# A change to a kernel

A Trainium2 kernel in raw Bass. Each change is traced through the code before it is run; then its result is given, and at the end why.

## The inputs

From the reference program:

~~~python
D_MODEL = 1024
BATCH = 1
SEQ = 512
DEPTH = 2
DEC_BATCH = 8
DEC_SEQ = 8
PAST_LEN = 2048
PAGE_SIZE = 128
D_MIX = D_MODEL
RET_HEADS = 4
RET_DK = D_MIX // 2 // RET_HEADS
RET_DV = RET_DK
RET_WIDTH = RET_HEADS * RET_DV
RET_CHUNK = 128
MLA_HEADS = 4
MLA_NOPE = 128
MLA_ROPE = 64
MLA_DV = (D_MIX - RET_WIDTH) // MLA_HEADS
MLA_WIDTH = MLA_HEADS * MLA_DV
Q_RANK = 384
KV_RANK = 256
MLA_SCALE = (MLA_NOPE + MLA_ROPE) ** -0.5
ATTN_BLOCK = 128
ROPE_BASE = 10000.0
EPS = 1e-6
GN_EPS = 1e-5
NEG_INF = -1e30
IN_COLS = 2 * RET_HEADS * RET_DK + 2 * RET_WIDTH + Q_RANK + KV_RANK + MLA_ROPE + MLA_WIDTH
kernel_name = "hymba_retention_mla_decode_step"
_drawn_inputs = setup_inputs
def setup_inputs(seed: int = 0) -> dict:
    key = jax.random.key(seed)
    ks = jax.random.split(key, 24)
    f32 = jnp.float32
    n_pages = PAST_LEN // PAGE_SIZE
    n_used = DEC_BATCH * n_pages
    n_pool = n_used + n_used // 4
    def nrm(k, shape, scale):
        return jax.random.normal(k, shape, f32) * scale
    def gain(k, n):
        return 1.0 + 0.02 * jax.random.normal(k, (DEPTH, n), f32)
    page_table = jax.random.permutation(ks[0], n_pool)[:n_used].reshape(DEC_BATCH, n_pages).astype(jnp.int32)
    return {
        "x_prompt": nrm(ks[1], (BATCH, SEQ, D_MODEL), 1.0),
        "x_sample": nrm(ks[2], (DEC_BATCH, DEC_SEQ, D_MODEL), 1.0),
        "cache_ckv": nrm(ks[3], (DEPTH, n_pool, PAGE_SIZE, KV_RANK), 1.0),
        "cache_kpe": nrm(ks[4], (DEPTH, n_pool, PAGE_SIZE, MLA_ROPE), 1.0),
        "state_ret": nrm(ks[5], (DEPTH, DEC_BATCH, RET_HEADS, RET_DK, RET_DV), 0.5),
        "page_table": page_table,
        "norm_w": gain(ks[6], D_MODEL),
        "w_in": nrm(ks[7], (DEPTH, D_MODEL, IN_COLS), D_MODEL ** -0.5),
        "q_a_norm_w": gain(ks[8], Q_RANK),
        "w_qb": nrm(ks[9], (DEPTH, Q_RANK, MLA_HEADS * (MLA_NOPE + MLA_ROPE)), Q_RANK ** -0.5),
        "qn_w": gain(ks[10], MLA_NOPE),
        "qp_w": gain(ks[11], MLA_ROPE),
        "kv_a_norm_w": gain(ks[12], KV_RANK),
        "kp_w": gain(ks[13], MLA_ROPE),
        "w_kb": nrm(ks[14], (DEPTH, KV_RANK, MLA_HEADS * MLA_NOPE), KV_RANK ** -0.5),
        "kn_w": gain(ks[15], MLA_NOPE),
        "w_vb": nrm(ks[16], (DEPTH, KV_RANK, MLA_HEADS * MLA_DV), KV_RANK ** -0.5),
        "ret_gn_w": gain(ks[17], RET_WIDTH),
        "w_out": nrm(ks[18], (DEPTH, D_MIX, D_MODEL), D_MIX ** -0.5),
    }
def setup_inputs(seed=0):
    import zlib
    import numpy as np
    out = dict(_drawn_inputs(seed))
    spreads = {}
    factors = {'cache_ckv': 2.788,
     'cache_kpe': 5.388,
     'q_a_norm_w': 8.0,
     'qn_w': 8.0,
     'qp_w': 8.0,
     'kv_a_norm_w': 2.865,
     'kp_w': 2.754,
     'kn_w': 8.0,
     'ret_gn_w': 4.887}
    for name, (base, spread) in spreads.items():
        noise = np.random.default_rng([zlib.crc32(name.encode()), seed]).standard_normal(out[name].shape)
        drawn = base * np.exp(spread * noise) if base else spread * noise
        out[name] = __import__('jax').numpy.asarray(drawn.astype(out[name].dtype))
    for name, factor in factors.items():
        out[name] = (out[name] * factor).astype(out[name].dtype)
    return out
~~~

## The kernel

This version passes the check below. Parts that the changes do not touch are left out, as marked.

~~~python
import numpy as np
import concourse.bass as bass
from concourse import mybir
from concourse.alu_op_type import AluOpType as ALU
FP32 = mybir.dt.float32
FP32R = mybir.dt.float32r
INT32 = mybir.dt.int32
ACT = mybir.ActivationFunctionType
AX = mybir.AxisListType
P = 128
DEPTH, D, SEQ = 2, 1024, 512
NB, NT = 8, 8
PAGE, NPAGE, POOL = 128, 16, 160
H, DK = 4, 128
ROPE, QR, KVR = 64, 384, 256
TILES = SEQ // P + 1
S_TILE = TILES - 1
ST = NB * NT
TOK = SEQ + ST
DC = D // P
KC = KVR // P
QC = QR // P
HW = H * DK
C_K, C_V, C_GR, C_QL = HW, 2 * HW, 3 * HW, 4 * HW
C_C = C_QL + QR
C_KPE = C_C + KVR
C_GA = C_KPE + ROPE
# ... lines 28 to 30 left out
GW = COLS // NG
# ... lines 32 to 34 left out
PAIRS = NPAGE // 2
HALF = NPAGE // 2
QUARTERS = 4
QPAGES = NPAGE // QUARTERS
KT = NPAGE + 1
HQ = H * NT
# ... lines 41 to 54 left out
    place = np.stack([p, p % NT], 1).astype(np.float64) + 1.0
# ... lines 56 to 76 left out
    at, place_of, cols = 0, {}, []
# ... lines 78 to 84 left out
def build(nc, x_prompt, x_sample, cache_ckv, cache_kpe, state_ret, page_table, norm_w, w_in, q_a_norm_w,
# ... lines 86 to 88 left out
    def place(name, shape, dt=FP32, at=base):
        n = 4 * int(np.prod(shape[1:]))
        tensor = nc.alloc_sbuf_tensor_at(name, shape, dt, offset=at[0])
        at[0] += (n + 31) // 32 * 32
        return tensor
# ... lines 94 to 98 left out
    ident, ones, neg_half = const_view("ident"), const_view("ones"), const_view("neg_half")
# ... lines 100 to 113 left out
    wq_hi = place("wq_hi", [P, KC, HQ + HW + HQ], FP32R)
    wq_lo = place("wq_lo", [P, KC, HQ + HW + HQ], FP32R)
# ... lines 116 to 123 left out
    KP_AT = S0_AT - 4 * NPAGE * ROPE
    HT_AT = END - 2 * 4 * DC * SEQ
    at = [HT_AT]
    hT_lo = place("hT_lo", [P, DC, SEQ], FP32R, at)
    hT_hi = place("hT_hi", [P, DC, SEQ], FP32R, at)
    at = [A0]
# ... lines 130 to 141 left out
    at = [NORM_AT]
# ... lines 143 to 149 left out
    at = [A0]
    QT_AT = at[0]
    qt32 = place("qt32", [P, KC, NB, H, NT], FP32, at)
    qt_hi = place("qt_hi", [P, KC, NB, H, NT], FP32R, at)
    qt_lo = place("qt_lo", [P, KC, NB, H, NT], FP32R, at)
    qp_s = place("qp_s", [P, NB, 2, H, NT], FP32, at)
    s_new = place("s_new", [P, NB, H, NT], FP32, at)
    AM_AT = at[0]
    olat = place("olat", [P, KC, H, ST], FP32, at)
# ... lines 159 to 163 left out
    gate = place("gate", [P, 2, HW], FP32, at)
    kpe_t = nc.alloc_sbuf_tensor_at("kpe_t", [P, 2, TILES, ROPE], FP32, offset=GATE_AT)
    assert RAW_AT <= D0 and GATE_AT + 4 * 2 * TILES * ROPE <= W0_AT
    gate_r = nc.alloc_sbuf_tensor_at("gate_r", [P, 2, HW], FP32, offset=NORM_AT)
    V = place("V", [P, TILES - 1, HW], FP32, at)
# ... lines 169 to 184 stand in the diff
    assert HT_AT <= S_AT and at[0] <= HT_AT + 4 * DC * N0
    on = place("on", [P, HW], FP32, at)
    read = nc.alloc_sbuf_tensor_at("read", [P, 2, HW], FP32, offset=S_AT)
    kn = place("kn", [P, H, DK], FP32, at)
# ... lines 189 to 192 left out
    def rope_t(t):
        a, b = (0, 1) if t % 2 == 0 else (2, 3)
        n = rows(t)
        return [z[0:n, i, COLS - 2 * HW:COLS].rearrange("p (h a k) -> p h a k", h=2 * H, a=2) for i in (a, b)]
# ... lines 197 to 199 left out
    at = [QT_AT]
# ... lines 201 to 203 left out
    at = [D0]
    assert NPAGE * KVR <= H * NB * DK
    ckv = [nc.alloc_sbuf_tensor_at("ckv0", [P, NPAGE, KVR], FP32, offset=S0_AT),
           place("ckv1", [P, NPAGE, KVR], FP32, at)]
    kp = [nc.alloc_sbuf_tensor_at("kp0", [P, NPAGE, ROPE], FP32, offset=KP_AT),
# ... lines 209 to 218 left out
    at = [W1_AT]
    cT_hi = place("cT_hi", [P, 2, 2 * KC, P], FP32R, at)
    cT_lo = place("cT_lo", [P, 2, 2 * KC, P], FP32R, at)
# ... lines 222 to 224 left out
    kpT = place("kpT", [P, 2, P], FP32, at)
    assert at[0] <= W_END, (at[0], W_END)
    at = [W_END]
# ... lines 228 to 231 left out
    ps = nc.alloc_psum_tensor("ps", [P, 8, 512], FP32)
    layer_sems = []
    def sem(name, per_layer=True):
        s = nc.alloc_semaphore(name)
        if per_layer:
            layer_sems.append(s)
        return s
    NBLK = H * S_TILE
# ... lines 240 to 250 left out
    N_PAIR = NB * PAIRS
    W_PAR = (None, 1, 0)
# ... lines 253 to 255 left out
    engines = ("tensor", "scalar", "vector", "gpsimd")
    fresh = sem("layer_counts_cleared", False)
    ident_in, const_in, pages_in = sem("identity_in", False), sem("const_in", False), sem("pages_in", False)
    x_in = [sem(f"x_in{t}", False) for t in range(TILES)]
    norm_in, wsmall_in, xold_in, s0_in, wout0_in, wout1_in = (sem(n) for n in
# ... lines 261 to 267 stand in the diff
        ("x_squared", "x_inv_root", "x_normed", "x_turned", "x_hi_kept", "x_lo_kept"))
    w_hi_ok, w_lo_ok, z_in_psum, z_kept = (sem(n) for n in
        ("w_hi_ready", "w_lo_ready", "z_in_psum", "z_kept"))
    pads_ok = sem("pads_zero")
    lat_sq, lat_rs, lat_ok, gr_tanh, gr_ok, gate_tanh, gate_ok = (sem(n) for n in
        ("latents_squared", "latents_inv_root", "latents_ready", "ret_gates_tanh", "ret_gates_ready",
         "gates_tanh", "gates_ready"))
    lat_turned, lat_kept, q_ps, q_sq, q_ss, qn_rs, qp_rs, qp_scaled, qp_ok, q_ok, q_turned, qp_turned, q_kept, qp_kept = (sem(n) for n in
        ("latents_turned", "latents_kept", "q_in_psum", "q_squared", "q_summed", "qn_inv_root", "qp_inv_root",
         "qp_scaled", "qp_ready", "qn_ready", "qn_turned", "qp_turned", "qn_kept", "qp_kept"))
    v_ps, k_ps, k_sq, k_ss, k_rs, k_ok, k_turned, k_kept, v_kept = (sem(n) for n in
        ("v_in_psum", "k_in_psum", "k_squared", "k_summed", "k_inv_root", "k_normed", "k_turned", "k_kept", "v_kept"))
    wkbT_ps, wkbT_kept, absorb_ps, absorb_kept, snew_ps, wkb_hi_ok, qkn_ok = (sem(n) for n in
        ("wkbT_in_psum", "wkbT_kept", "absorbed_in_psum", "absorbed_kept", "new_scores_in_psum",
         "wkb_hi_ready", "qkn_ready"))
    rope2, rope_mix, roped, r_turned, r_kept, a_ps, a_ok, o_ps, kvs_ps, s_ok, r_mean, r_rs, r_norm, y_ret = (
        sem(n) for n in
# ... lines 285 to 287 left out
    qs_ps, qs_kept, vm_ok, up_ps, up_ok, up_scaled = (sem(n) for n in
        ("step_read_in_psum", "step_read_kept", "step_v_masked", "step_update_in_psum",
         "step_state_added", "step_state_scaled"))
    sc_ps, sc_max, p_ok, pT_ps, pT_kept, po_ps, po_ok = (sem(n) for n in
        ("attn_scores_in_psum", "attn_max_ready", "attn_probs_ready", "attn_probs_turned",
         "attn_probs_kept", "attn_out_in_psum", "attn_y_ready"))
    c_turned, c_hi_ok, c_lo_ok, kp_turned, kpT_ok, kk_ps, kk_sq, kk_kept, kk_ss, kk_rs = (sem(n) for n in
        ("page_latents_turned", "page_hi_kept", "page_lo_kept", "page_kpe_turned", "page_kpe_kept",
         "page_keys_in_psum", "page_keys_squared", "page_scores_kept", "page_keys_summed", "page_inv_root"))
    qs_ok, rp_ps, rp_kept, ds_ok, m1_ok, m1_turned, m2_ok, mb_ps, sh_ok, pr_ok = (sem(n) for n in
        ("sequence_queries_beside_w", "rotary_scores_in_psum", "rotary_scores_kept", "half_scores_ready",
         "max_over_tiles", "max_turned", "max_diagonal", "max_spread", "scores_shifted", "probs_ready"))
    den_ok, den_ps, pv_ps, pv_all, on_ok, ot_ps, pv_ok = (sem(n) for n in
        ("denominators_summed", "denominators_turned", "latents_attended_a_quarter", "latents_attended", "latents_divided",
         "attended_turned", "attended_kept"))
    dy_ps = sem("decode_v_in_psum")
# ... lines 304 to 310 stand in the diff
                    y_ready, y_turned, y_hi, y_lo, out_ps, x_new, out_s_moved] + raw_in + page_in
# ... lines 312 to 321 stand in the diff
        return z[0:rows(t), t, c0:c0 + n]
    @block.sync
    def _(sp):
        yp_t = y_prompt[0].rearrange("(t p) d -> p t d", p=P)
# ... lines 326 to 328 left out
        def spread(dst, src, l, n, done):
            row = src[l:l + 1, :] if isinstance(l, int) else src[bass.ds(l, 1), :]
            sp.dma_start(dst, row.to_broadcast((P, n))).then_inc(done, 16)
        def load_norm(l):
            spread(norm_b[:, :], norm_w, l, D, norm_in)
# ... lines 334 to 336 left out
        def load_small(l):
# ... lines 338 to 342 left out
            for n, w in enumerate((qn_w, kn_w)):
                row = w[l:l + 1, :] if isinstance(l, int) else w[bass.ds(l, 1), :]
                sp.dma_start(qk_w[:, n:n + 1], row.rearrange("l (p o) -> (l p) o", o=1)).then_inc(wsmall_in, 16)
            for dst, w in ((wqb, w_qb), (wkb, w_kb), (wvb, w_vb)):
                sp.dma_start(dst[:, :, :], w.rearrange("l (c p) n -> l p c n", p=P)[l]).then_inc(wsmall_in, 16)
        def load_x(t):
            src = x_sample.rearrange("b t d -> (b t) d") if t == S_TILE else x_prompt[0, t * P:(t + 1) * P, :]
            sp.dma_start(zc(t, 0, D), src).then_inc(x_in[t], 16)
# ... lines 351 to 362 left out
        for L in range(DEPTH):
            for g in range(1, NG):
                for k in range(4):
                    sp.wait_ge(w_lo_ok, N_W * L + g * 4 + (k - 3))
# ... lines 367 to 373 left out
            sp.dma_start(ckv_p[L:L + 1, 0, :, :].rearrange("l (t p) k -> p (l t) k", p=P),
                           z[:, 0:S_TILE, C_C:C_C + KVR]).then_inc(out_done, 16)
            sp.dma_start(kpe_p[L:L + 1, 0, :, :].rearrange("l (t p) k -> p (l t) k", p=P),
                           kpe[:, 0:S_TILE, :]).then_inc(out_done, 16)
            sp.dma_start(ckv_s[L:L + 1, :, :, :].rearrange("l b t k -> (l b t) k"),
                           zc(S_TILE, C_C, KVR)).then_inc(out_done, 16)
            sp.dma_start(kpe_s[L:L + 1, :, :, :].rearrange("l b t k -> (l b t) k"),
                           kpe[0:ST, S_TILE, :]).then_inc(out_done, 16)
            for h in range(H):
                sp.wait_ge(up_scaled, h + 1)
                sp.dma_start(ret_s[L:L + 1, :, h, :, :].rearrange("l b k e -> k (l b) e"),
                             S0[:, h, :, :]).then_inc(out_done, 16)
# ... lines 386 to 391 left out
            def load_seq(seq, b, wait, quarters=range(QUARTERS)):
                for k in quarters:
                    numbers = [load_page(seq, b, k * QPAGES + n) for n in range(QPAGES)]
                    if wait is not None:
                        sp.wait_ge(pv_ps, (wait + L * NB) * QUARTERS + (k + 1))
                    for n, v in enumerate(numbers):
                        sp.dma_start(kp[b][:, k * QPAGES + n, :], kpe_rows[bass.ds(v, 1), :, :]
                                     .rearrange("l p k -> (l p) k")).then_inc(page_in[QUARTERS * b + k], 16)
                        sp.dma_start(ckv[b][:, k * QPAGES + n, :], ckv_rows[bass.ds(v, 1), :, :]
                                     .rearrange("l p k -> (l p) k")).then_inc(page_in[QUARTERS * b + k], 16)
            sp.wait_ge(out_done, 16 * OUTS * (L + 1))
            sp.wait_ge(absorb_ps, 1)
            load_seq(0, 0, None)
# ... lines 405 to 419 stand in the diff
            old_s = ys_t if L else x_sample.rearrange("b t d -> (b t) d")
            sp.dma_start(z[:, 0:S_TILE, 0:D], old_p).then_inc(xold_in, 16)
# ... lines 422 to 427 stand in the diff
            sp.wait_ge(dy_ps, L + 1)
            n = OG[3] - OG[2]
            for k in range(4):
                sp.dma_start(raw[:, k, :, 0:n], w_out_t[L][:, 2 * k:2 * k + 2, OG[2]:OG[3]]).then_inc(raw_in[k], 16)
            def store(g):
                cols = slice(OG[g], OG[g + 1])
                sp.wait_ge(x_new, N_OUT * L + NTH[g, S_TILE])
                sp.dma_start(yp_t[:, :, cols], z[:, 0:S_TILE, cols]).then_inc(x_out, 16)
                sp.dma_start(ys_t[:, cols], z[0:ST, S_TILE, cols]).then_inc(x_out, 16)
            if L + 1 < DEPTH:
# ... lines 438 to 441 left out
                for k in range(4):
                    sp.wait_ge(w_lo_ok, N_W * L + 4 * (NG + 2) + k + 1)
# ... lines 444 to 448 left out
        sp.wait_ge(x_out, 16 * X_OUTS * DEPTH)
    @block.tensor
    def _(pe):
# ... lines 452 to 456 left out
        def tile_products(out, t, w_h, w_l, chunks=range(DC), w0=None):
            for c in chunks:
                if w0 is not None and c % 2 == 0:
                    pe.wait_ge(w_lo_ok, w0 + c // 2 + 1)
# ... lines 461 to 468 left out
        for L in range(DEPTH):
# ... lines 470 to 499 left out
            for g in range(1, NG):
                pe.wait_ge(w_lo_ok, N_W * L + g * 4 + 4)
# ... lines 502 to 626 left out
            def step_update(h):
                pe.wait_ge(vm_ok, h + 1)
                pe.wait_ge(r_norm, 1)
# ... lines 630 to 636 left out
            def ret_out(k):
# ... lines 638 to 642 left out
                if k >= 2:
                    pe.wait_ge(s_ok, k - 1)
# ... lines 645 to 659 left out
            def scores(n):
# ... lines 661 to 668 left out
                if n >= 2:
                    pe.wait_ge(po_ok, n - 1)
# ... lines 671 to 674 left out
            def turn_probs(n):
# ... lines 676 to 682 left out
                for j in range(i + 1):
                    m = pe.transpose(ps[:, 5, j * P:(j + 1) * P], pr[:, n % 2, j * P:(j + 1) * P], ident)
                m.then_inc(pT_ps, 1)
            def attend(n):
                i, h = divmod(n, H)
                pe.wait_ge(pT_kept, n + 1)
                if h == 0:
                    pe.wait_ge(v_kept, i + 1)
                for j in range(i + 1):
# ... lines 692 to 697 stand in the diff
            q_project(0)
            ret_turn(0)
            v_project(0)
            ret_scores(0)
# ... lines 702 to 789 left out
            attend(12)
            ret_out(S_TILE)
            scores(14)
            attend(13)
# ... lines 794 to 818 stand in the diff
                par = q % 2
                if q == 0:
                    pe.wait_ge(qs_ok, seq + 1)
                pe.wait_ge(c_lo_ok, n + 1)
# ... lines 823 to 828 stand in the diff
                            for side in range(2):
                                w0 = b * HQ + side * CUT
                                m = pe.matmul(ps[:, 1 + 2 * j + side, 0:CUT], x, w[:, c, w0:w0 + CUT],
                                              start=c == 0 and k == 0, stop=c == KC - 1 and k == 2)
                    m.then_inc(kk_ps, 1)
            def pair_rotary(n, seq, b, q, first):
                par = q % 2
                if not (first and q == 0):
                    pe.wait_ge(rp_kept, n)
                pe.wait_ge(kpT_ok, n + 1)
                pe.matmul(ps[:, 6, 0:2 * HQ], kpT[:, par, :],
                          qp_s[:, bass.ds(seq - S1, 1), :, :, :].rearrange("p b j h q -> p (b j h q)"),
                          start=True, stop=True).then_inc(rp_ps, 1)
            O_MT, O_MB, O_PV, O_DEN, O_T = 0, P, P + HQ, P + HQ + KVR, P + HQ + KVR + 1
            def tail_max_turn(s):
                pe.wait_ge(m1_ok, s + 1)
                pe.transpose(ps[:, 7, O_MT:O_MT + P], m1[:, :], ident).then_inc(m1_turned, 1)
# ... lines 846 to 867 left out
            def tail_turn(s):
                pe.wait_ge(on_ok, s + 1)
                for c in range(KC):
                    o = P + HQ + KVR + 16 + c * HQ
                    m = pe.matmul(ps[:, 7, o:o + HQ], on_s[:, c * P:(c + 1) * P], fold, start=True, stop=True)
                m.then_inc(ot_ps, 1)
            def sequence(seq, b, use, next_use, first, last):
# ... lines 875 to 883 stand in the diff
                    if q == 2 and not first:
                        tail_max_turn(seq - 1)
                    pair_keys(n, seq, b, q, first, (1,))
                    pair_rotary(n, seq, b, q, first)
                    if not first:
                        if q == 2:
                            tail_max_spread(seq - 1)
                        if q == 4:
                            tail_attend(seq - 1, 1 - b)
                        if q == 5:
                            tail_den(seq - 1)
                        if q == 6:
                            tail_turn(seq - 1)
            def y_turn(t):
# ... lines 898 to 900 left out
                for half in range(2):
                    u = 2 * t + half
                    if u == 0:
                        pe.wait_ge(c_lo_ok, N_PAIR * (L + 1))
                    elif u == 1:
                        pe.wait_ge(kpT_ok, N_PAIR * (L + 1))
                    else:
                        pe.wait_ge(y_lo, N_Y * L + u - 1)
                    c0 = C_GA if half else C_GR
# ... lines 910 to 920 left out
            def out_begin(g, t):
                if g == 0:
                    if t == 0:
                        pe.wait_ge(w_lo_ok, N_W * L + 4 * (NG + 1))
# ... lines 925 to 931 left out
                else:
                    if t == 0:
                        pe.wait_ge(w_lo_ok, N_W * L + 4 * (NG + g + 1))
# ... lines 935 to 941 left out
            def decoded_values():
                pe.wait_ge(pv_ok, NB * (L + 1))
                for h in range(H):
                    for c in range(KC):
# ... lines 946 to 952 stand in the diff
                sequence(i * 2 + S1, 0, i + 1, i + 1, False, False)
            last = S1 + NB - 1
            sequence(last, 1, NB // 2, None, False, True)
# ... lines 956 to 979 left out
            if L + 1 < DEPTH:
                pe.wait_ge(fresh, L + 1)
# ... lines 982 to 984 left out
    def _(act):
        def keep_hi(t, banks, turned, n0, kept, scale):
            n = rows(t)
            for half in range(2):
# ... lines 989 to 991 left out
                act.activation(hT_s[:, cs, 0:ST] if t == S_TILE else hT_hi[:, cs, t * P:t * P + n],
                               ps[:, banks[u % len(banks)], :].rearrange("p (c n) -> p c n", c=4)[:, :, 0:n],
                               ACT.Copy, scale=scale).then_inc(kept, 1)
        act.wait_ge(cleared, 1)
        for L in range(DEPTH):
            def square_x(t):
# ... lines 998 to 1002 left out
                act.drain()
                act.sem_inc(x_sq, 1)
            def keep_x_hi(t):
                keep_hi(t, X_BANKS, x_turned, 0, x_hi, 1.0)
            def split(g, chunks=range(4)):
                for k in chunks:
# ... lines 1009 to 1013 left out
                    act.activation(w_hi[(g + L) % 2][:, 2 * k:2 * k + 2, :], raw[:, k, :, :], ACT.Copy)\
                        .then_inc(w_hi_ok, 1)
# ... lines 1016 to 1124 left out
            def keep_qp(t):
                n = rows(t)
                act.wait_ge(qp_turned, t + 1)
                src = ps[0:ROPE, 2, :].rearrange("p (h n) -> p h n", h=H)[:, :, 0:n]
# ... lines 1129 to 1247 left out
            ret_keep(S_TILE)
            keep_q(S_TILE)
            keep_qp(S_TILE)
            keep_probs(12)
# ... lines 1252 to 1263 stand in the diff
                if not first:
                    act.wait_ge(rp_ps, n - 1)
                act.activation(cT_hi[:, par, :, :].rearrange("p a n -> p (a n)"), ps[:, 0, :], ACT.Copy)\
                    .then_inc(c_hi_ok, 1)
                act.wait_ge(kp_turned, n + 1)
                act.activation(kpT[:, par, :], ps[:, 5, 0:P], ACT.Copy).then_inc(kpT_ok, 1)
            def square_pair(n, seq, b, q, first):
                CUT = (HQ + HW) // 2
                if not first:
                    act.wait_ge(kk_ss, n - 1)
                for j in range(2):
# ... lines 1275 to 1277 left out
                    src = ps[:, 1 + 2 * j, 0:HQ] if b == 0 else ps[:, 2 + 2 * j, CUT - HQ:CUT]
                    act.activation(nope[:, b, 2 * q + j, :], src, ACT.Copy).then_inc(kk_kept, 1)
                act.wait_ge(rp_ps, n + 1)
                act.activation(rot[:, b, 2 * q:2 * q + 2, :].rearrange("p n c -> p (n c)"), ps[:, 6, 0:2 * HQ],
                               ACT.Copy).then_inc(rp_kept, 1)
# ... lines 1283 to 1285 left out
            def split_out(g, chunks=range(4)):
                n = OG[g + 1] - OG[g]
                for k in chunks:
                    if k == 0 and g == 0:
                        act.wait_ge(wout0_in, 16 * 4 * (L + 1))
                    if k == 0 and g == 1:
                        act.wait_ge(wout1_in, 16 * 4 * (L + 1))
                        act.wait_ge(ds_ok, 2 * NB * (L + 1))
# ... lines 1294 to 1297 left out
                    src = (wout0[:, k, :, :], wout1[:, k, :, :], raw[:, k, :, 0:n])[g]
                    dst = w0_hi if g == 0 else w_hi[W_PAR[g]]
                    act.activation(dst[:, 2 * k:2 * k + 2, 0:n], src, ACT.Copy).then_inc(w_hi_ok, 1)
            def move_out(g, L):
# ... lines 1302 to 1305 left out
                act.activation(out_s[:, 0:n_cols], ps[ST:P, BANK[S_TILE], 0:n_cols], ACT.Copy).then_inc(out_s_moved, 1)
            def keep_y_hi(t):
                keep_hi(t, Y_BANKS, y_turned, N_Y * L, y_hi, 0.5)
            def sequence(seq, b, first, last):
                for q in range(PAIRS):
                    n = seq * PAIRS + q
                    if q + 1 < PAIRS or not last:
                        keep_pair(n + 1, (q + 1) % PAIRS, first and q == 0)
                    if q == 0 and not first:
                        act.wait_ge(ds_ok, seq * 2 - 1)
                    if last and q + 1 == PAIRS:
                        keep_y_hi(0)
                    square_pair(n, seq, b, q, first and q < 2)
                    if q == 3 and not first:
                        tail_exp(seq - 1, 1 - b)
                    if first and q == 7:
# ... lines 1322 to 1328 stand in the diff
                sequence(i * 2 + S1, 0, False, False)
            last = S1 + NB - 1
            sequence(last, 1, False, True)
            keep_y_hi(1)
# ... lines 1333 to 1340 left out
            if L + 1 == DEPTH:
                move_out(2, L)
    @block.vector
    def _(dve):
        def keep_lo(t, banks, turned, hi, n0, kept, scale):
            n = rows(t)
            for half in range(2):
# ... lines 1348 to 1353 left out
                dve.scalar_tensor_tensor(
                    out=lo_t, in0=ps[:, banks[u % len(banks)], :].rearrange("p (c n) -> p c n", c=4)[:, :, 0:n],
                    scalar=scale, in1=hi_t.bitcast(FP32), op0=ALU.mult, op1=ALU.subtract).then_inc(kept, 1)
        dve.memset(stat[:, :], 0.0)
        dve.drain()
        dve.sem_inc(cleared, 2)
        dve.memset(z[ST:P, S_TILE, :], 0.0)
        for L in range(DEPTH):
# ... lines 1362 to 1366 left out
            def split(g, chunks=range(4)):
                w = (g + L) % 2
                for k in chunks:
                    dve.wait_ge(w_hi_ok, N_W * L + 4 * g + k + 1)
                    dve.tensor_tensor(w_lo[w][:, 2 * k:2 * k + 2, :], raw[:, k, :, :],
                                      w_hi[w][:, 2 * k:2 * k + 2, :].bitcast(FP32), ALU.subtract)\
                        .then_inc(w_lo_ok, 1)
            def keep_x_lo(t):
                keep_lo(t, X_BANKS, x_turned, x_hi, 0, x_lo, 1.0)
            def keep_z(g, tiles=range(TILES)):
                for t in tiles:
                    n = rows(t)
                    dve.wait_ge(z_in_psum, TILES * g + t + 1)
                    dst = z[0:n, t, g * GW:(g + 1) * GW]
                    if t == S_TILE:
                        dve.wait_ge(z_s_moved, g + 1)
                        dve.tensor_tensor(dst, ps[0:n, BANK[t], 0:GW], dst, ALU.add).then_inc(z_kept, 1)
                    else:
                        dve.tensor_scalar(dst, ps[0:n, BANK[t], 0:GW], 1.0, None, ALU.mult).then_inc(z_kept, 1)
            if L == 0:
                dve.wait_ge(norm_in, 16)
# ... lines 1388 to 1418 left out
            def rope_cos(t):
                n = rows(t)
                src = z[0:n, t, 0:2 * HW].rearrange("p (a k) -> p a k", k=DK // 2)
# ... lines 1422 to 1547 left out
            def new_scores_out():
# ... lines 1549 to 1555 left out
                dve.drain()
                dve.tensor_tensor(sn, ps[0:ST, 1, 0:NB * HQ], sn, ALU.add)
                dve.drain()
# ... lines 1559 to 1569 left out
            def ret_stats(k):
# ... lines 1571 to 1574 left out
                dve.drain()
                for h in range(H):
                    dve.bn_aggr(mv[0:n, h, :], bn[0:n, h, :])
                dve.drain()
                dve.sem_inc(r_mean, 1)
            def ret_state(k):
# ... lines 1581 to 1583 left out
                if k == 1:
                    dve.tensor_tensor(S[:, :, :], kv, dec, ALU.mult).then_inc(s_ok, 1)
                else:
                    dve.tensor_tensor(S[:, :, :], kv, S[:, :, :], ALU.add)
                    dve.drain()
                    dve.tensor_tensor(S[:, :, :], S[:, :, :], dec, ALU.mult).then_inc(s_ok, 1)
            def ret_norm(k):
                n = rows(mix_tile(k))
                dve.wait_ge(r_rs, k + 1)
                if k >= 1:
                    dve.wait_ge(y_ret, k)
# ... lines 1595 to 1597 left out
                m.then_inc(r_norm, 1)
# ... lines 1599 to 1603 left out
            def attn_max(n):
# ... lines 1605 to 1608 left out
                dve.drain()
                dve.tensor_reduce(mx[:, n, 1:2], ps[:, 3 + n % 2, 0:(i + 1) * P], AX.X, ALU.max, negate=True)\
                    .then_inc(sc_max, 1)
            def attn_out(n):
                i, h = divmod(n, H)
                dve.wait_ge(po_ps, n + 1)
                dve.reciprocal(mx[:, n, 3:4], mx[:, n, 2:3])
                dve.drain()
# ... lines 1617 to 1622 stand in the diff
                dve.tensor_copy(c_new[0:ST, :], zc(S_TILE, C_C, KVR))
                dve.drain()
            clear()
            gates(0)
# ... lines 1627 to 1703 left out
            ret_state(S_TILE)
            attn_out(13)
            attn_max(14)
            ret_norm(S_TILE)
# ... lines 1708 to 1716 stand in the diff
            dve.memset(mdiag[:, :], 0.0)
            dve.drain()
            def keep_pair(n, q, first):
                par = q % 2
                dve.wait_ge(c_hi_ok, n + 1)
# ... lines 1722 to 1734 stand in the diff
                c0 = HQ * (1 - b)
                dve.tensor_reduce(kss[:, hs, 2 * k:2 * k + 2, :],
                                  ksq[:, q % 2, :, c0:c0 + HW].rearrange("p j (h k) -> p j h k", h=H),
                                  AX.X, ALU.add).then_inc(kk_ss, 1)
            def half_scores(s, b, hs):
                dve.wait_ge(rp_kept, s * PAIRS + (hs + 1) * (PAIRS // 2))
                dve.wait_ge(kk_rs, s * PAIRS + (hs + 1) * (PAIRS // 2))
# ... lines 1742 to 1746 left out
                dve.drain()
                dve.tensor_tensor(Ssc[:, b, half, :], rot[:, b, half, :], Tn[:, :, :], ALU.add).then_inc(ds_ok, 1)
                dve.drain()
            def tail_max(s, b):
                src = s_new[0:ST, bass.ds(s - S1, 1), :, :].rearrange("p b h q -> p (b h q)")
                dve.tensor_copy(Ssc[0:ST, b, NPAGE, :], src)
                dve.drain()
                dve.tensor_reduce(m1[:, 0:HQ], Ssc[:, b, :, :].rearrange("p n c -> p c n"), AX.X, ALU.max)\
                    .then_inc(m1_ok, 1)
            def tail_diag(s):
                dve.wait_ge(m1_turned, s + 1)
                dve.tensor_reduce(m2[:, :], ps[0:HQ, 7, 0:P], AX.X, ALU.max)
                dve.drain()
                dve.tensor_scalar(mdiag[0:HQ, :], ident[0:HQ, 0:HQ], m2[:, 0:1], None, ALU.mult).then_inc(m2_ok, 1)
            def tail_shift(s, b):
                dve.wait_ge(mb_ps, s + 1)
                dve.tensor_tensor(Ssc[:, b, :, :], Ssc[:, b, :, :],
                                  ps[:, 7, P:P + HQ].rearrange("p (o c) -> p o c", o=1)
                                  .to_broadcast((P, KT, HQ)), ALU.subtract).then_inc(sh_ok, 1)
            def tail_den(s, b):
                dve.wait_ge(pr_ok, s + 1)
                dve.tensor_reduce(den[:, 0, :], Pr[:, b, :, :].rearrange("p n c -> p c n"), AX.X, ALU.add)
                dve.drain()
                dve.tensor_copy(den[:, 1:GROUPS, :], den[:, 0:1, :].to_broadcast((P, GROUPS - 1, HQ)))\
                    .then_inc(den_ok, 1)
            def tail_divide(s):
                dve.wait_ge(den_ps, s + 1)
                dve.reciprocal(rden[:, :], ps[:, 7, P + HQ + KVR:P + HQ + KVR + 1])
                dve.drain()
# ... lines 1776 to 1784 left out
            def split_out(g, chunks=range(4)):
                n = OG[g + 1] - OG[g]
                for k in chunks:
                    dve.wait_ge(w_hi_ok, N_W * L + 4 * (NG + g) + k + 1)
                    src = (wout0[:, k, :, :], wout1[:, k, :, :], raw[:, k, :, 0:n])[g]
                    hi, lo = (w0_hi, w0_lo) if g == 0 else (w_hi[W_PAR[g]], w_lo[W_PAR[g]])
                    dve.tensor_tensor(lo[:, 2 * k:2 * k + 2, 0:n], src, hi[:, 2 * k:2 * k + 2, 0:n].bitcast(FP32),
                                      ALU.subtract).then_inc(w_lo_ok, 1)
            def keep_y_lo(t):
                keep_lo(t, Y_BANKS, y_turned, y_hi, N_Y * L, y_lo, 0.5)
            def x_add(g, t, L):
# ... lines 1796 to 1799 left out
                if t == S_TILE:
                    dve.wait_ge(out_s_moved, 3 * L + g + 1)
                    dve.tensor_tensor(x, out_s[:, 0:n_cols], x, ALU.add)
                    dve.drain()
# ... lines 1804 to 1808 left out
            def sequence(seq, b, first, last):
                for q in range(PAIRS):
# ... lines 1811 to 1822 left out
                    if q == 1 and not first:
                        half_scores(seq - 1, 1 - b, 1)
                        tail_max(seq - 1, 1 - b)
                    if first and q == 7:
# ... lines 1827 to 1829 left out
                    if last and q + 1 == PAIRS:
                        keep_y_lo(0)
                    sum_pair(n, b, q)
                    if q == 4:
                        half_scores(seq, b, 0)
                        if not first:
# ... lines 1836 to 1843 stand in the diff
                sequence(i * 2 + S1, 0, False, False)
            last = S1 + NB - 1
            sequence(last, 1, False, True)
            keep_y_lo(1)
# ... lines 1848 to 1855 left out
            dve.wait_ge(xold_in, 32 * (L + 1))
# ... lines 1857 to 1876 left out
    def _(pool):
        def inv_root(dst, src, tmp, n, mean, eps, done, rows_=P):
            pool.tensor_scalar(tmp, src, mean, eps, ALU.mult, ALU.add)
            pool.drain()
# ... lines 1881 to 1889 left out
        for L in range(DEPTH):
            if L:
                pool.wait_ge(fresh, L)
# ... lines 1893 to 1895 left out
            def rope_sin(t):
# ... lines 1897 to 1900 left out
                src = z[0:n, t, 0:2 * HW].rearrange("p (a k) -> p a k", k=DK // 2)
# ... lines 1902 to 1935 left out
            def rope_q(t):
# ... lines 1937 to 1946 left out
                pool.drain()
# ... lines 1948 to 1957 left out
            def ret_root(k):
                n = rows(mix_tile(k))
                pool.wait_ge(r_mean, k + 1)
                if k >= 1:
                    pool.wait_ge(r_norm, k)
                inv_root(rstat[0:n, 40:44], mv[0:n, :, 1], pool_tmp[0:n, 40:44], 4, 1.0, GN_EPS, r_rs, n)
            def ret_y(k):
                t = mix_tile(k)
                pool.wait_ge(r_norm, k + 1)
                pool.tensor_tensor(zc(t, C_GR, HW), zc(t, C_GR, HW), on[0:rows(t), :], ALU.mult).then_inc(y_ret, 1)
# ... lines 1968 to 1974 left out
            def pads():
                pool.memset(qp_s[:, :, :, :, :], 0.0)
                pool.drain()
                pool.memset(qpT[ROPE:P, :, :, :], 0.0)
                pool.memset(kpeT[ROPE:P, :], 0.0)
                pool.drain()
                pool.sem_inc(pads_ok, 1)
# ... lines 1982 to 2010 left out
            rope_q(S_TILE)
            ret_root(3)
            ret_y(3)
# ... lines 2014 to 2021 stand in the diff
                return ap.rearrange("p (a b) -> p a b", a=1).to_broadcast((P, 2, H))
            def pair_norms(n, s, q, first):
                hs, k = divmod(q, PAIRS // 2)
# ... lines 2025 to 2028 left out
                pool.drain()
                pool.tensor_tensor(tmp, tmp, spread_col(key_mean[:, 1:2]), ALU.add)
                pool.drain()
                if k == 0 and not first:
                    pool.wait_ge(ds_ok, s * 2 + (hs - 1))
# ... lines 2034 to 2061 left out
~~~

## The check

Each version is built for the chip and then run in the instruction-level simulator with its race detector on. The run must end, and the outputs must be finite and agree with the reference within bounds. A version can fail by a data race, a semaphore race, a deadlock, NaN or inf, wrong values, a read of memory that it has not written, or a refusal by the build. The simulator fills memory that was never written with NaN and refuses most reads of bytes that still belong to an earlier tile.

## Change 1, to the kernel above

~~~diff
--- before.py
+++ after.py
@@ -169,16 +169,16 @@
     knT = place("knT", [P, H, SEQ], FP32, at)
     kpeT = place("kpeT", [P, TOK], FP32, at)
     qnT = place("qnT", [P, 2, H, P], FP32, at)
-    qpT = place("qpT", [P, 2, H, P], FP32, at)
-    cT = place("cT", [P, 2, KC, P], FP32, at)
     qlT = place("qlT", [P, 2, QC, P], FP32, at)
-    pr = place("pr", [P, 2, SEQ], FP32, at)
-    prT = place("prT", [P, 2, SEQ], FP32, at)
-    mx = place("mx", [P, 16, 4], FP32, at)
     qsq = place("qsq", [P, H, DK + ROPE], FP32, at)
     ksq_p = place("ksq_p", [P, H, DK], FP32, at)
     qn = place("qn", [P, H, DK], FP32, at)
     qp = place("qp", [P, 3, H, ROPE], FP32, at)
+    qpT = place("qpT", [P, 2, H, P], FP32, at)
+    cT = place("cT", [P, 2, KC, P], FP32, at)
+    pr = place("pr", [P, 2, SEQ], FP32, at)
+    prT = place("prT", [P, 2, SEQ], FP32, at)
+    mx = place("mx", [P, 16, 4], FP32, at)
     qkT = place("qkT", [P, 2 * H, P], FP32, at)
     S_AT = at[0]
     S = place("S", [P, H, DK], FP32, at)
@@ -261,7 +261,6 @@
         ("norm_w_in", "wsmall_in", "xold_in", "s0_in", "wout0_in", "wout1_in"))
     raw_in = [sem(f"raw_in{k}") for k in range(4)]
     page_in = [sem(f"page_in{k}") for k in range(2 * QUARTERS)]
-    stage = sem("stage_done")
     out_done, state_out, x_out = sem("out_done"), sem("state_out"), sem("x_out", False)
     cleared = sem("cleared", False)
     x_sq, x_rs, x_normed, x_turned, x_hi, x_lo = (sem(n) for n in
@@ -304,7 +303,7 @@
     z_s_moved, out_s_moved = sem("z_sample_lo_moved"), sem("out_sample_lo_moved")
     y_ready, y_turned, y_hi, y_lo, out_ps, x_new = (sem(n) for n in
         ("y_ready", "y_turned", "y_hi_kept", "y_lo_kept", "out_in_psum", "x_new_ready"))
-    running_sems = [stage, out_done, state_out, norm_in, wsmall_in, xold_in, wout0_in, wout1_in, w_hi_ok, w_lo_ok,
+    running_sems = [out_done, state_out, norm_in, wsmall_in, xold_in, wout0_in, wout1_in, w_hi_ok, w_lo_ok,
                     c_turned, c_hi_ok, c_lo_ok, kp_turned, kpT_ok, kk_ps, kk_sq, kk_kept, kk_ss, kk_rs,
                     qs_ok, rp_ps, rp_kept, ds_ok, m1_ok, m1_turned, m2_ok, mb_ps, sh_ok, pr_ok,
                     den_ok, den_ps, pv_ps, pv_all, on_ok, ot_ps, pv_ok, dy_ps,
@@ -312,10 +311,6 @@
     OUTS = 8
     X_OUTS = 6
     SMALL = 10
-    def stage_end(eng, L):
-        eng.drain()
-        eng.sem_inc(stage, 1)
-        eng.wait_ge(stage, len(engines) * (L + 1))
     block_cm = nc.Block()
     block = block_cm.__enter__()
     def zc(t, c0, n):
@@ -405,15 +400,12 @@
             sp.wait_ge(s_ok, S_TILE)
             sp.dma_start(ret_p[L:L + 1, 0, :, :, :].rearrange("l h k e -> k (l h) e"),
                          S[:, :, :]).then_inc(state_out, 16)
-            sp.wait_ge(stage, 4 * (L + 1))
+            sp.wait_ge(po_ok, NBLK)
+            sp.wait_ge(y_ret, TILES)
             sp.wait_ge(state_out, 16 * (L + 1))
             for k in range(4):
                 sp.dma_start(wout0[:, k, :, :], w_out_t[L][:, 2 * k:2 * k + 2, 0:N0]).then_inc(wout0_in, 16)
             load_seq(1, 1, None)
-            for s in layer_sems:
-                if s not in running_sems:
-                    sp.sem_clear(s)
-            sp.sem_inc(fresh, 1)
             if L:
                 sp.wait_ge(x_out, 16 * X_OUTS)
             old_p = yp_t if L else x_prompt[0].rearrange("(t p) d -> p t d", p=P)
@@ -422,6 +414,12 @@
             sp.dma_start(z[0:ST, S_TILE, 0:D], old_s).then_inc(xold_in, 16)
             for k in range(4):
                 sp.dma_start(wout1[:, k, :, :], w_out_t[L][:, 2 * k:2 * k + 2, OG[1]:OG[2]]).then_inc(wout1_in, 16)
+            if L + 1 < DEPTH:
+                sp.wait_ge(ds_ok, 2 * NB * L + 1)
+                for s in layer_sems:
+                    if s not in running_sems:
+                        sp.sem_clear(s)
+                sp.sem_inc(fresh, 1)
             with sp.Fori(1, NB // 2) as i:
                 load_seq(i * 2, 0, i * 2 - 2)
                 load_seq(i * 2 + 1, 1, i * 2 - 1)
@@ -692,6 +690,19 @@
                     m = pe.matmul(ps[:, 3 + n % 2, 0:DK], prT[:, n % 2, j * P:(j + 1) * P],
                                   V[:, j, h * DK:(h + 1) * DK], start=j == 0, stop=j == i)
                 m.then_inc(po_ps, 1)
+            S1 = L * NB
+            def first_pages():
+                pe.wait_ge(page_in[0], (1 + L * (NB // 2)) * (2 * QPAGES * 16))
+                pe.wait_ge(s_ok, S_TILE)
+                for j in range(2):
+                    for c in range(KC):
+                        m = pe.transpose(ps[:, 6, (2 * j + c) * P:(2 * j + c + 1) * P],
+                                         ckv[0][:, j, c * P:(c + 1) * P], ident)
+                m.then_inc(c_turned, 1)
+            def first_rotary_keys():
+                pe.wait_ge(r_norm, TILES)
+                pe.transpose(ps[:, 7, 0:P], kp[0][:, 0:2, :].rearrange("p n k -> p (n k)"), ident)\
+                    .then_inc(kp_turned, 1)
             pe.wait_ge(wsmall_in, 16 * SMALL * (L + 1))
             latents(0)
             turn_wkb()
@@ -794,25 +805,23 @@
             new_scores()
             scores(15)
             turn_probs(14)
+            first_pages()
             attend(14)
             turn_probs(15)
+            first_rotary_keys()
             attend(15)
-            stage_end(pe, L)
-            S1 = L * NB
             CUT = (HQ + HW) // 2
-            def turn_pair(n, b, q, use, first):
+            def turn_pair(n, b, q, use):
                 if q % (QPAGES // 2) == 0:
                     pe.wait_ge(page_in[QUARTERS * b + q // (QPAGES // 2)],
                                (use + L * (NB // 2)) * (2 * QPAGES * 16))
-                if not first:
-                    pe.wait_ge(c_lo_ok, n)
+                pe.wait_ge(c_lo_ok, n)
                 for j in range(2):
                     for c in range(KC):
                         m = pe.transpose(ps[:, 0, (2 * j + c) * P:(2 * j + c + 1) * P],
                                          ckv[b][:, 2 * q + j, c * P:(c + 1) * P], ident)
                 m.then_inc(c_turned, 1)
-                if not first:
-                    pe.wait_ge(kpT_ok, n)
+                pe.wait_ge(kpT_ok, n)
                 pe.transpose(ps[:, 5, 0:P], kp[b][:, 2 * q:2 * q + 2, :].rearrange("p n k -> p (n k)"), ident)\
                     .then_inc(kp_turned, 1)
             def pair_keys(n, seq, b, q, first, tiles):
@@ -823,6 +832,8 @@
                 for j in tiles:
                     if not (first and q == 0):
                         pe.wait_ge(kk_kept, n * 2 + (j - 1))
+                    elif j == 1:
+                        pe.wait_ge(po_ok, NBLK)
                     for c in range(KC):
                         a = (cT_hi[:, par, 2 * j + c, :], cT_lo[:, par, 2 * j + c, :])
                         for k, (x, w) in enumerate(((a[0], wq_hi), (a[0], wq_lo), (a[1], wq_hi))):
@@ -875,9 +886,9 @@
                 for q in range(PAIRS):
                     n = seq * PAIRS + q
                     if q + 1 < PAIRS:
-                        turn_pair(n + 1, b, q + 1, use, False)
+                        turn_pair(n + 1, b, q + 1, use)
                     elif not last:
-                        turn_pair(n + 1, 1 - b, 0, next_use, False)
+                        turn_pair(n + 1, 1 - b, 0, next_use)
                     if last and q + 1 == PAIRS:
                         y_turn(0)
                     pair_keys(n, seq, b, q, first, (0,))
@@ -946,7 +957,6 @@
                         m = pe.matmul(ps[0:ST, 7, h * DK:(h + 1) * DK], olat[:, c, h, :],
                                       wvb[:, c, h * DK:(h + 1) * DK], start=c == 0, stop=c == KC - 1)
                 m.then_inc(dy_ps, 1)
-            turn_pair(S1 * PAIRS, 0, 0, 1, True)
             sequence(S1, 0, 1, 1, True, False)
             with pe.Fori(1, NB // 2) as i:
                 sequence(i * 2 + (S1 - 1), 1, i, i + 1, False, False)
@@ -1252,12 +1262,20 @@
             probs(13)
             keep_absorbed()
             keep_probs(13)
+            S1 = L * NB
+            def first_pages_hi():
+                act.wait_ge(c_turned, S1 * PAIRS + 1)
+                act.activation(cT_hi[:, 0, :, :].rearrange("p a n -> p (a n)"), ps[:, 6, :], ACT.Copy)\
+                    .then_inc(c_hi_ok, 1)
+            def first_rotary_keys():
+                act.wait_ge(kp_turned, S1 * PAIRS + 1)
+                act.activation(kpT[:, 0, :], ps[:, 7, 0:P], ACT.Copy).then_inc(kpT_ok, 1)
             probs(14)
             keep_probs(14)
             probs(15)
+            first_pages_hi()
             keep_probs(15)
-            stage_end(act, L)
-            S1 = L * NB
+            first_rotary_keys()
             def keep_pair(n, q, first):
                 par = q % 2
                 act.wait_ge(c_turned, n + 1)
@@ -1322,7 +1340,6 @@
                         split_out(0, (0,))
                     if last and q in W0_AT_PAIR:
                         split_out(0, (W0_AT_PAIR.index(q) + 1,))
-            keep_pair(S1 * PAIRS, 0, True)
             sequence(S1, 0, True, False)
             with act.Fori(1, NB // 2) as i:
                 sequence(i * 2 + (S1 - 1), 1, False, False)
@@ -1617,6 +1634,19 @@
                 y = z[:, i, C_GA + h * DK:C_GA + (h + 1) * DK]
                 dve.scalar_tensor_tensor(out=y, in0=ps[:, 3 + n % 2, 0:DK], scalar=mx[:, n, 3:4], in1=y,
                                          op0=ALU.mult, op1=ALU.mult).then_inc(po_ok, 1)
+            S1 = L * NB
+            def beside_w(seq, b):
+                c0 = b * (HQ + HW)
+                for dst, src in ((wq_hi, qt_hi), (wq_lo, qt_lo)):
+                    m = dve.tensor_copy(dst[:, :, c0:c0 + HQ],
+                                        src[:, :, bass.ds(seq - S1, 1), :, :].rearrange("p c b h q -> p c (b h q)")
+                                        .bitcast(FP32))
+                m.then_inc(qs_ok, 1)
+            def first_pages_lo():
+                dve.wait_ge(c_hi_ok, S1 * PAIRS + 1)
+                dve.tensor_tensor(cT_lo[:, 0, :, :].rearrange("p a n -> p (a n)"), ps[:, 6, :],
+                                  cT_hi[:, 0, :, :].rearrange("p a n -> p (a n)").bitcast(FP32),
+                                  ALU.subtract).then_inc(c_lo_ok, 1)
             def clear():
                 dve.memset(am[ST:P, :, 0:ST], 0.0)
                 dve.memset(c_new[ST:P, :], 0.0)
@@ -1708,9 +1738,9 @@
             attn_max(15)
             new_scores_out()
             attn_out(14)
+            beside_w(S1, 0)
+            first_pages_lo()
             attn_out(15)
-            stage_end(dve, L)
-            S1 = L * NB
             for b in range(2):
                 dve.memset(Ssc[ST:P, b, NPAGE, :], NEG)
             dve.memset(m1[:, HQ:P], 0.0)
@@ -1722,13 +1752,6 @@
                 dve.tensor_tensor(cT_lo[:, par, :, :].rearrange("p a n -> p (a n)"), ps[:, 0, :],
                                   cT_hi[:, par, :, :].rearrange("p a n -> p (a n)").bitcast(FP32),
                                   ALU.subtract).then_inc(c_lo_ok, 1)
-            def beside_w(seq, b):
-                c0 = b * (HQ + HW)
-                for dst, src in ((wq_hi, qt_hi), (wq_lo, qt_lo)):
-                    m = dve.tensor_copy(dst[:, :, c0:c0 + HQ],
-                                        src[:, :, bass.ds(seq - S1, 1), :, :].rearrange("p c b h q -> p c (b h q)")
-                                        .bitcast(FP32))
-                m.then_inc(qs_ok, 1)
             def sum_pair(n, b, q):
                 dve.wait_ge(kk_sq, n * 2 + 2)
                 hs, k = divmod(q, PAIRS // 2)
@@ -1836,8 +1859,6 @@
                             tail_den(seq - 1, 1 - b)
                     if q == 5 and not last:
                         beside_w(seq + 1, 1 - b)
-            beside_w(S1, 0)
-            keep_pair(S1 * PAIRS, 0, True)
             sequence(S1, 0, True, False)
             with dve.Fori(1, NB // 2) as i:
                 sequence(i * 2 + (S1 - 1), 1, False, False)
@@ -2014,8 +2035,6 @@
             k_root(S_TILE)
             ret_root(S_TILE)
             ret_y(S_TILE)
-            pool.wait_ge(out_done, 16 * OUTS * (L + 1))
-            stage_end(pool, L)
             S1 = L * NB
             key_mean = const_view("key_mean")
             def spread_col(ap):
~~~

### Trace

1. The diff in order.
- SBUF layout: `qpT`, `cT`, `pr`, `prT`, `mx` move behind `qp`. The set of tensors before `qkT` is unchanged.
- `stage` and `stage_end` go, along with the entry in `running_sems`.
- Sync: the stage wait becomes `po_ok >= NBLK` and `y_ret >= TILES`. The clears and `fresh` move behind `ds_ok >= 2*NB*L + 1`, and only for `L + 1 < DEPTH`.
- Tensor: `first_pages` (bank 6, `c_turned`) and `first_rotary_keys` (bank 7, `kp_turned`) are added; `turn_pair` loses `first`; `pair_keys` gains a `po_ok` wait.
- Scalar: `first_pages_hi` and `first_rotary_keys` replace `keep_pair(S1 * PAIRS, 0, True)`.
- Vector: `beside_w(S1, 0)` and `first_pages_lo` run before `attn_out(15)`.
- Pool: the `out_done` wait and the barrier go.

2. Layout. `qpT` is 2*4*128*4 = 4096 B, `cT` 2048, `pr` 4096, `prT` 4096, `mx` 256. Those crossed are `qsq` 3072, `ksq_p` 2048, `qn` 2048, `qp` 3072, and `qlT` 3072 changes neighbours. All are multiples of 32, so the sum, `S_AT`, and the assertion on `HT_AT` are unchanged. `prT` now starts 10240 B higher. Space closes.

3. Does the early page work deadlock? Tensor order: `scores(15)`, `turn_probs(14)`, `first_pages`, `attend(14)`, `turn_probs(15)`, `first_rotary_keys`, `attend(15)`. `first_pages` needs `page_in[0]` at 128 for L=0: 4 pages times 2 transfers times 16 = 128. For L=1 it is (1+4)*128 = 640, and four uses per layer give 512 before it. Sync issues these after `out_done` reaches 16*8 and `absorb_ps`. `out_done` needs `up_scaled`, from per-head updates whose call sites are left out; these belong to the section before the last scores, since the old order also needed them before the barrier. `s_ok >= 4` comes from `ret_state(S_TILE)`, which Vector issues before `attn_max(14)`.

4. Scalar: `probs(15)` needs the maximum of block 15, which Vector issues before `attn_out(14)`, and needs `scores(15)`, already issued by Tensor. Then `first_pages_hi` waits for `c_turned` 1, with nothing of Tensor's after it required. `keep_probs(14)` precedes it, so `attend(14)` has `pT_kept` 15. Vector `attn_out(14)` needs `po_ps` 15, from `attend(14)`. Vector then waits for `c_hi_ok` 1. `turn_probs(15)` needs probabilities 15, already made. `first_rotary_keys` waits for `r_norm` 5 from `ret_norm(S_TILE)`, whose `y_ret` 4 is independent. `attend(15)` waits for `pT_kept` 16 and Scalar gives it before waiting for `kp_turned`. No cycle appears.

5. Does the main loop's handoff still count correctly? At q=0, `turn_pair(1)` waits `c_lo_ok >= 1` and `kpT_ok >= 1`, each given once by the first-pair work. Tensor's second-layer values start at 64 and `turn_pair(65)` waits 65. Scalar and Vector use `S1 * PAIRS + 1` = 65. The increments of the removed `keep_pair` and `turn_pair` are replaced one for one. `beside_w` still gives one `qs_ok`. Counts close.

6. Bank 6. Could the pair transpose overwrite a retention state still being read? The wait `s_ok >= S_TILE` precedes it; the state update on Vector is finished by then. Later, `pair_rotary(0)` rewrites bank 6. Readers are Scalar (`c_hi_ok`) and Vector (`c_lo_ok`, which Vector raises after its own wait on `c_hi_ok`). `pair_keys` waits `c_lo_ok >= 1` first, and that closes it. The two readers are also ordered with each other, so no ACT/DVE collision, which the Trainium skill's PSUM page says is an error even between reads. Other uses of bank 6 may be in omitted lines.

7. Bank 7. It takes the rotary keys after `r_norm >= 5`. Scalar reads it before `kpT_ok` 1. The next bank-7 write printed is `tail_max_turn` in the second sequence, far behind waits on `kpT_ok`. Closed.

8. Banks 0 and 5. `turn_pair(1)` writes bank 0 after `c_lo_ok` 1, which Vector reaches after `new_scores_out`. Bank 5 was read by `keep_probs(15)`; Scalar raises `kpT_ok` 1 after it, since its queue is strict FIFO.

9. Banks 1 to 4. `pair_keys(..., (0,))` writes 1 and 2 after `c_lo_ok` 1, so Vector's read of bank 1 for the new scores is done. Tile 1 writes 3 and 4. `attn_out(15)` reads bank 3+15%2 = 4, and `attn_out(14)` bank 3. Could that collide? The added `elif j == 1: pe.wait_ge(po_ok, NBLK)` covers 16 increments. Closed.

10. Are clears ordered? `ds_ok` first rises in `half_scores(seq, b, 0)` at q=4, after `kk_rs` 4 from Pool and `rp_kept` 4 from Scalar. Pool must have passed all its attention-phase waits to reach `pair_norms`. Scalar and Tensor likewise: Tensor's late `po_ok` wait is in pair 0. Vector is in its own order. Sync's new waits on `po_ok` and `y_ret` precede its clears. For L=1, 2*8*1+1 = 17. `ds_ok` is a running semaphore, so it is not reset. Sequence 0 needs only pages already requested, so Sync waiting there before loading sequence 2 cannot block. `fresh` is waited at L+1 only when another layer follows; Pool waits `fresh, L` for L=1. Dropping the last increment leaves no waiter.

11. Loads into reused memory. `wout0` and `ckv1` follow 16 `po_ok` and 5 `y_ret`. Pool's last printed read, in `ret_y(S_TILE)`, is thereby finished. `po_ok` 16 comes after `attend(15)` and after `beside_w` and `first_pages_lo` on Vector. Earlier attention reads by Scalar precede `pT_kept` 16. `first_rotary_keys` on Scalar touches only bank 7 and `kpT`. The state store is covered by `state_out`.

12. Pool's missing `out_done` wait: can Pool reuse a stored buffer early? Its first page work follows Tensor's pair keys, which follow `page_in[0]`, issued after `out_done`. Vector's `first_pages_lo` has the same chain before the memsets. Closed.

13. New early SBUF writes: `cT_hi[:, 0]`, `cT_lo[:, 0]`, and `kpT[:, 0]` at `W1_AT` onwards, while `attend(14)` and `attend(15)` still read `prT` and `V`. `knT`, `qnT`, `qpT` are read last by `scores(15)`, before `c_turned` in Tensor's order. The reorder puts finished scratch (`qlT`, `qsq`, `ksq_p`, `qn`, `qp`) before the live `pr`, `prT`, `mx`. The value of `W1_AT` and the tensors between `cT_lo` and `kpT` are left out, so whether `kpT` misses `prT` cannot be computed. The same holds for Vector's `Ssc`, `m1`, `mdiag` memsets against Pool's last read of `on`, which no wait orders. These are possibilities without a printed overlap.

14. `beside_w` early: it writes columns 0 to 31 of `wq_hi` and `wq_lo`, outside the middle `HW` columns. Its source is `qt_hi`/`qt_lo`; Vector consumed the result of the new scores just before. The producing lines are left out, but the consumed product orders them if it reads those halves.

15. Weighing. Counts, bank handoffs and clears close on printed lines. The riskiest access is the early bank-6 and `cT`/`kpT` write set; its PSUM half closes by `s_ok`, `c_lo_ok` and `po_ok`, its SBUF half rests on the purposeful layout shift with addresses unseen. The forecast is a pass, with a data race on `kpT`, `prT` or `on` as the main alternative.

Verdict before the run: it passes the check (chance of passing: 75 in 100).

### Result

The version passed the check. It also gave the right result on a Trainium2 chip.

## Why change 1 passed

A near version failed with a data race:

~~~text
PsumBankConflict: PSUM bank conflict (core 0): DVE READ(ps) and the earlier PE WRITE(ps) both use PSUM bank 4, partitions 0-31, and nothing orders them: the earlier instruction is PE instruction #1377 and engine DVE is only synchronized with PE instructions through #1356.
Prior Instruction I-5212 :  PE Matmult out=[dt.float32@ps_set+2048:[[4096, 128], [1, 272]]] in=[dt.float32r@wq_lo_62_set+272:[[1152, 128], [1, 272]], dt.float32r@cT_hi_129_set+256:[[1024, 128], [1, 128]]] start_tensor_calc=False stop_tensor_calc=False tile_size=(128, 128) tile_position=(0, 0) 
[cut]
~~~

From that version to this one:

~~~diff
--- before.py
+++ after.py
@@ -415,11 +415,13 @@
             for k in range(4):
                 sp.dma_start(wout1[:, k, :, :], w_out_t[L][:, 2 * k:2 * k + 2, OG[1]:OG[2]]).then_inc(wout1_in, 16)
+            if L + 1 < DEPTH:
+                sp.wait_ge(ds_ok, 2 * NB * L + 1)
+                for s in layer_sems:
+                    if s not in running_sems:
+                        sp.sem_clear(s)
+                sp.sem_inc(fresh, 1)
             with sp.Fori(1, NB // 2) as i:
                 load_seq(i * 2, 0, i * 2 - 2)
                 load_seq(i * 2 + 1, 1, i * 2 - 1)
-            for s in layer_sems:
-                if s not in running_sems:
-                    sp.sem_clear(s)
-            sp.sem_inc(fresh, 1)
             sp.wait_ge(dy_ps, L + 1)
             n = OG[3] - OG[2]
@@ -831,4 +833,6 @@
                     if not (first and q == 0):
                         pe.wait_ge(kk_kept, n * 2 + (j - 1))
+                    elif j == 1:
+                        pe.wait_ge(po_ok, NBLK)
                     for c in range(KC):
                         a = (cT_hi[:, par, 2 * j + c, :], cT_lo[:, par, 2 * j + c, :])
~~~

The place most easily broken is PSUM bank 4 at the handoff to the first page pair. `attn_out(15)` reads `ps[:, 3 + n % 2, 0:DK]`, bank 4, on Vector. `beside_w(S1, 0)` and `first_pages_lo()` now run before it, so `c_lo_ok` reaches 1 while that read is pending. Tensor's `pe.wait_ge(c_lo_ok, n + 1)` therefore covers `attn_out(14)` but not `attn_out(15)`. The line that closes this is `elif j == 1: pe.wait_ge(po_ok, NBLK)`: 16 increments, the last made by `attn_out(15)`.

The near version lacks that wait. Its message shows a write to `ps_set+2048`, which is bank 4, 272 columns wide, from `wq_lo_62_set+272` and `cT_hi_129_set+256`. That is `pair_keys` at q 0, j 1, side 1, c 0. The message does not print the Vector instruction; it is likely `attn_out(15)`. The instruction gap supports this if waits carry no number: five transposes, 12 matmuls of tile 0 and four of tile 1 make 21, and 1377 − 1356 = 21, putting #1356 at the end of `attend(15)`.

In the old kernel Vector finished `attn_out(15)` before `stage_end` and before its first `c_lo_ok`. The rule, from the PSUM skill page and the message, is that two engines on one bank and quadrant must be ordered. Tile 0 needs no such wait: it writes banks 1 and 2.

The trace in hindsight. The forecast was right. Step 9 decided it: it put `attn_out(15)` in bank 4 and closed the collision by `po_ok` at 16. Step 10 is false where it says "For L=1, 2*8*1+1 = 17": the wait stands under `if L + 1 < DEPTH`, so it is emitted only for L=0, with value 1, and Sync has no wait for 17. The other recounted numbers hold, among them the 10240 B shift, 128 and 640 for `page_in`, and 65 for the second layer. Steps 3, 13 and 14 leaned on left-out lines for `up_scaled`, `W1_AT`, `on` and the new-score reads. The simulator pass reports no race on `kpT`, `prT`, `on` or the `wq_hi` and `wq_lo` copies.

To carry over. When a phase barrier is removed and the next phase's first work moves ahead of the last read of the old phase on the same engine, check that at least one semaphore the next writer waits on is raised after that read. Do it per PSUM bank.
